# A change to a kernel

A Trainium2 kernel in Tile. Each change is traced through the code before it is run; then its result is given, and at the end why.

## The inputs

From the reference program:

~~~python
D_MODEL = 1024
BATCH = 1
SEQ = 512
DEPTH = 2
D_FF = 2816
PLE_DIM = 256
CONV_WIDTH = 3
CONV_CH = 512
S5_CH = 512
S5_GROUP = 16
S5_GROUPS = S5_CH // S5_GROUP
S5_STATE = 64
AB_IN = 3 * CONV_CH + S5_CH
N_HEADS = 8
HEAD_DIM = 128
N_KV_HEADS = 2
IDX_HEADS = 8
IDX_DIM = 64
TOPK_MAX = 256
Q_BLOCK = 128
C_SIZES = (N_HEADS * HEAD_DIM, N_KV_HEADS * HEAD_DIM, N_KV_HEADS * HEAD_DIM,
           IDX_HEADS * IDX_DIM, IDX_DIM, IDX_HEADS)
C_SPLITS = tuple(int(v) for v in np.cumsum(C_SIZES)[:-1])
C_IN = int(sum(C_SIZES))
ROPE_THETA = 500000.0
ROT_FRAC = 4
LN_EPS = 1e-5
DN_ALPHA = (2 * DEPTH) ** 0.25
DN_BETA = (8 * DEPTH) ** -0.25
N_EVEN = (DEPTH + 1) // 2
N_ODD = DEPTH // 2
kernel_name = 'hybrid_conv_s5_dsa_macaron_deepnorm'
~~~

The reference program's inputs, by name, type and shape:

~~~text
x: float32 [1, 512, 1024]
p: float32 [2, 1, 512, 256]
positions: int32 [1, 512]
ln_g: float32 [2, 3, 1024]
ln_b: float32 [2, 3, 1024]
ffn_w1: float32 [2, 2, 1024, 2816]
ffn_w3: float32 [2, 2, 1024, 2816]
ffn_w2: float32 [2, 2, 2816, 1024]
ple_w_proj: float32 [2, 256, 1024]
ple_w_gate: float32 [2, 1024, 1024]
ab_w_in: float32 [1, 1024, 2048]
ab_w_out: float32 [1, 1024, 1024]
conv_w: float32 [1, 3, 512]
s5_lam_re: float32 [1, 32, 64]
s5_lam_im: float32 [1, 32, 64]
s5_log_dt: float32 [1, 32]
s5_b_re: float32 [1, 32, 64, 16]
s5_b_im: float32 [1, 32, 64, 16]
s5_c_re: float32 [1, 32, 16, 64]
s5_c_im: float32 [1, 32, 16, 64]
s5_d: float32 [1, 512]
s5_w_glu: float32 [1, 512, 512]
s5_b_glu: float32 [1, 512]
c_w_in: float32 [1, 1024, 2120]
c_w_out: float32 [1, 1024, 1024]
~~~

## The kernel

This version passes the check below. Parts that the changes do not touch are left out, as marked.

~~~python
import math
from contextlib import ExitStack
import numpy as np
import concourse.bass as bass
import concourse.tile as tile
from concourse import mybir
from concourse._compat import with_exitstack
F = mybir.dt.float32
R = mybir.dt.float32r
I32 = mybir.dt.int32
AF = mybir.ActivationFunctionType
OP = mybir.AluOpType
P = 128
T = 512
HALF = T // 2
D = 1024
KD = D // P
FF = 2816
NF = FF // P
ALPHA = math.sqrt(2.0)
# ... lines 21 to 27 stand in the diff
FAR = -1.0e30
TOPK = 128
WI_SCALE = 8 ** -0.5 * 64 ** -0.5
QK_SCALE = P ** -0.5
def short_parts(x, n):
    out = []
    for _ in range(n):
        m, e = math.frexp(x)
        part = math.ldexp(math.floor(m * 256), e - 8)
        out.append(part)
        x -= part
# ... lines 39 to 49 stand in the diff
    def _load(self):
        i = self.loaded
        src = self.pieces[i]
        w = src.shape[-1]
        t = self.raw_pool.tile([P, WIDE], F, name="wraw", tag="wraw")
        self.nc.sync.dma_start(t[:, :w], src)
        self.raw[i] = (t, w)
        self.loaded += 1
    def _split(self):
# ... lines 59 to 61 left out
        t, w = self.raw.pop(i)
        hi = self.pool.tile([P, WIDE], R, name="whi", tag="whi")
        lo = self.pool.tile([P, WIDE], R, name="wlo", tag="wlo")
        self.nc.scalar.copy(hi[:, :w], t[:, :w])
        self.lo_engine.tensor_sub(lo[:, :w], t[:, :w], hi[:, :w].bitcast(F))
        self.got[i] = (hi, lo)
        self.split += 1
    def ahead(self):
        while self.loaded < min(self.n, self.freed + self.LOAD):
            self._load()
        while self.split < min(self.n, self.freed + self.SPLIT):
            self._split()
    def take(self):
        i = self.used
        while self.split <= i:
            self._split()
        self.used += 1
        return self.got.pop(i)
    def free(self, n=1):
        for _ in range(n):
            self.freed += 1
            self.ahead()
class Norm:
    def __init__(self, p, ln, h):
        self.p, self.ln, self.h = p, ln, h
        self.fwd, self.bk = {}, {}
        self.st = p.work.tile([P, 2, 2, 6], F, name="lnst")
    def banks(self, q):
        if q not in self.fwd:
            tag = "L" if q == 0 else ("U" if self.h == 0 else "D")
            self.fwd[q] = [self.p.bank(tag) for _ in range(2)]
        return self.fwd[q]
    def transposes(self, js):
        p = self.p
        for q in range(2):
            for j in js:
                t0 = self.h * HALF + q * P
                b = self.banks(q)[j // 4]
                p.nc.tensor.transpose(b[:, (j % 4) * P:(j % 4 + 1) * P], p.u[:, j, t0:t0 + P], p.ident)
# ... lines 101 to 111 stand in the diff
        v.tensor_scalar(y.bitcast(I32), y.bitcast(I32), -1.0, float(0x5F3759DF), op0=OP.mult, op1=OP.add)
        v.tensor_scalar(n, n, -0.5, None, op0=OP.mult)
        for _ in range(3):
            v.tensor_mul(z, y, y)
            v.tensor_mul(z, z, n)
            v.scalar_tensor_tensor(y, z, 1.5, y, op0=OP.add, op1=OP.mult)
        v.scalar_tensor_tensor(m, mv[:, :, 0], -1.0, y, op0=OP.mult, op1=OP.mult)
        self.y, self.m = y, m
        self.tn = [p.work.tile([P, D], F, name="tn", tag="t4") for _ in range(2)]
    def scale(self, c):
        nc = self.p.nc
        for q in range(2):
            o, i = self.tn[q][:, c * T:(c + 1) * T], self.banks(q)[c]
            y, m = self.y[:, q:q + 1], self.m[:, q:q + 1]
            if q == 0:
                nc.scalar.activation(o, i, AF.Identity, bias=m, scale=y)
            else:
                nc.vector.tensor_scalar(o, i, y, m, op0=OP.mult, op1=OP.add)
    def back(self, jp):
        p = self.p
        b = p.bank(("U", "L")[jp // 2] if self.h == 0 else ("L", "D")[jp // 2])
        self.bk[jp] = b
        for s in range(2):
            for q in range(2):
                p.nc.tensor.transpose(b[:, s * HALF + q * P:s * HALF + (q + 1) * P],
                                      self.tn[q][:, (2 * jp + s) * P:(2 * jp + s + 1) * P], p.ident)
    def out(self, jp):
        p, nc = self.p, self.p.nc
        cols = slice(self.h * HALF, (self.h + 1) * HALF)
        xh, xl = p.x
        for s in range(2):
# ... lines 143 to 170 stand in the diff
    def __init__(self, ctx, tc, a):
        self.ctx, self.tc, self.nc, self.a = ctx, tc, tc.nc, a
        nc = self.nc
        ctx.enter_context(tc.manual_schedule())
        self.keep = ctx.enter_context(tc.tile_pool(name="keep", bufs=1))
        self.work = ctx.enter_context(tc.tile_pool(name="work", bufs=2))
# ... lines 177 to 187 stand in the diff
        self.lnw = self.keep.tile([P, 6, 2, KD], F, name="lnw")
        self.bgs = None
        self.pending = None
    def bank(self, tag):
        return self.psum.tile([P, T], F, name=tag, tag=tag, bufs={"U": 4, "D": 2, "L": 2}[tag])
    def pair(self):
        return tuple(self.pairs.tile([P, KD, T], R, name=f"x{s}", tag=f"x{s}") for s in "hl")
    def bg(self, n=1):
        for _ in range(n):
            if self.bgs is not None and next(self.bgs, self) is self:
                self.bgs = None
    def bg_all(self):
        while self.bgs is not None:
            self.bg()
    def mm(self, out, w, x, ks, xs, cols, first=True, last=True):
        (wh, wl), (xh, xl) = w, x
        n = len(ks)
        for i, (k, xk) in enumerate(zip(ks, xs)):
            s = slice(k * P, (k + 1) * P)
            for j, (p, q) in enumerate(((wh, xh), (wh, xl), (wl, xh))):
# ... lines 208 to 213 stand in the diff
        self.mm(b, w, self.x, range(KD), range(KD), slice(0, T))
        self.ws.free()
        return b
    def group(self, done):
        ws = self.ws
        w = [ws.take() for _ in range(4)]
        p = [self.bank("U") for _ in range(4)]
        for h in range(2):
            cols = slice(h * HALF, (h + 1) * HALF)
            for m in range(0, 4, 2):
                for k in range(KD):
                    for q in (m, m + 1):
# ... lines 226 to 234 stand in the diff
        p = [self.bank("U") for _ in range(4)]
        for k in range(KD):
            for q in range(4):
                self.mm(p[q], w[q], self.x, [k], [k], slice(0, T), k == 0, k == KD - 1)
        for m in range(0, 4, 2):
            ws.free(2)
            done(m, p[m:m + 2])
    def split_pair(self, pair, j, src, lo=None):
        nc = self.nc
        hi, low = pair
        nc.scalar.copy(hi[:, j, :], src)
        (lo or nc.gpsimd).tensor_sub(low[:, j, :], src, hi[:, j, :].bitcast(F))
    def begin(self):
        nc, ws = self.nc, self.ws
        self.x = self.pair()
        ws._load()
        for k in range(KD):
            nc.sync.dma_start(self.u[:, k, :], self.a["x"][:, k, :])
            if k in (1, 3, 5):
                ws._load()
        nc.scalar.dma_start(self.lnw, self.a["lnw"])
        io = self.work.tile([P, P], I32, name="io", tag="t4")
        nc.gpsimd.iota(io, pattern=[[1, P]], base=0, channel_multiplier=-1)
        nc.vector.tensor_scalar(self.ident, io, 0.0, None, op0=OP.is_equal)
        ws._split()
        for k in range(KD):
            self.split_pair(self.x, k, self.u[:, k, :], nc.vector if k % 3 else nc.gpsimd)
            if k in (1, 3, 5):
                ws._split()
    def gate(self, pa, pb, g, i):
        nc = self.nc
        t = self.work.tile([P, 2, T], F, name="gt", tag="t4")
        nc.scalar.activation(t[:, 0], pa, AF.Silu)
        nc.vector.scalar_tensor_tensor(t[:, 1], t[:, 0], 0.5, pb, op0=OP.mult, op1=OP.mult)
        self.split_pair(g, i, t[:, 1])
    def ffn(self, ln, bg=0):
        ws = self.ws
        for c, (f0, f1) in enumerate(CHUNKS):
            g = self.pair()
            f = f0
            if c == 0:
                run = self.group if self.pending else self.group_whole
                run(lambda m, b: self.gate(b[0], b[1], g, m // 2))
                self.pending = None
# ... lines 279 to 287 left out
            if c < len(CHUNKS) - 1:
                for j in range(KD):
                    self.down(ws.take(), 0, g, range(n), j, c == 0)
                    ws.free()
                    self.bg(bg)
            else:
                self.bg_all()
                n -= TAIL
                per = KD // n
                for j in range(KD):
                    if j % per == 0:
                        w = ws.take()
                    self.down(w, (j % per) * n, g, range(n), j, False)
                    if j % per == per - 1:
                        ws.free()
                self.tail(g, n, ln)
    def down(self, w, k0, g, fs, j, first):
        d = self.bank("D")
        self.mm(d, w, g, range(k0, k0 + len(fs)), fs, slice(0, T))
        self.add_u(self.u[:, j, :], d, first)
    def add_u(self, u, d, first):
        if first:
            self.nc.vector.scalar_tensor_tensor(u, u, ALPHA, d, op0=OP.mult, op1=OP.add)
        else:
            self.nc.vector.tensor_add(u, u, d)
# ... lines 313 to 318 stand in the diff
            if h == 1:
                self.x = self.pair()
            for jp in range(4):
                d = self.bank("D")
                for s in range(2):
                    o = d[:, s * HALF:(s + 1) * HALF]
# ... lines 325 to 330 stand in the diff
                self.add_u(uu, d.rearrange("p (s t) -> p s t", s=2), False)
                if jp:
# ... lines 333 to 338 stand in the diff
        n, r, e = (pool.tile(shape, F, name=f"ex{s}", tag=f"e{s}") for s in "nre")
        c = pool.tile(shape, F, name="exc", tag="ec")
        v.tensor_scalar(c, x, -150.0, 100.0, op0=OP.max, op1=OP.min)
        v.tensor_scalar(n, c, 1.4426950408889634, ROUND, op0=OP.mult, op1=OP.add)
        yield
        v.tensor_scalar(n, n, ROUND, None, op0=OP.subtract)
        v.scalar_tensor_tensor(r, n, -0.693359375, c, op0=OP.mult, op1=OP.add)
        yield
        v.scalar_tensor_tensor(r, n, 2.12194440e-4, r, op0=OP.mult, op1=OP.add)
        v.tensor_scalar(n, n, -127.0, 128.0, op0=OP.max, op1=OP.min)
        yield
        v.tensor_scalar(n.bitcast(I32), n, 127.0, 8388608.0, op0=OP.add, op1=OP.mult)
        v.tensor_scalar(e, r, 1 / 5040, None, op0=OP.mult)
        yield
        for k in (720, 120, 24, 6, 2, 1):
            v.scalar_tensor_tensor(e, e, 1.0 / k, r, op0=OP.add, op1=OP.mult)
            yield
        v.scalar_tensor_tensor(out, e, 1.0, n, op0=OP.add, op1=OP.mult)
        yield
    def sin_cos(self, pool, sin, cos, x, shape):
        v = self.nc.vector
        n, r, q, s = (pool.tile(shape, F, name=f"sc{s}", tag=f"e{s}") for s in "nrec")
        src = x
        for big in (8192.0, 1.0):
            v.tensor_scalar(n, src, 1 / (math.pi * big), ROUND, op0=OP.mult, op1=OP.add)
# ... lines 364 to 366 left out
            for part in PI_PARTS:
                v.scalar_tensor_tensor(r, n, -part * big, src, op0=OP.mult, op1=OP.add)
                src = r
                yield
        v.tensor_scalar(s, n, 0.5, -0.25, op0=OP.mult, op1=OP.add)
        yield
        v.tensor_scalar(s, s, ROUND, ROUND, op0=OP.add, op1=OP.subtract)
        yield
        v.scalar_tensor_tensor(n, s, -2.0, n, op0=OP.mult, op1=OP.add)
        yield
        v.tensor_scalar(n, n, -2.0, 1.0, op0=OP.mult, op1=OP.add)
# ... lines 378 to 381 left out
        for out, k0 in ((sin, 15), (cos, 14)):
            v.tensor_scalar(out, q, (-1) ** (k0 // 2) / f(k0), None, op0=OP.mult)
            yield
            for k in range(k0 - 2, 1, -2):
                v.scalar_tensor_tensor(out, out, (-1) ** (k // 2) / f(k), q, op0=OP.add, op1=OP.mult)
                yield
        v.scalar_tensor_tensor(sin, sin, 1.0, r, op0=OP.add, op1=OP.mult)
# ... lines 389 to 391 left out
        v.scalar_tensor_tensor(cos, cos, 1.0, n, op0=OP.add, op1=OP.mult)
        yield
    def cmul(self, pool, out, a, b, shape, tag):
        v = self.nc.vector
        t = pool.tile(shape, F, name="cm", tag=tag)
# ... lines 397 to 401 left out
        t = pool.tile(shape, F, name="cm", tag=tag)
# ... lines 403 to 407 left out
    def s5_setup(self, es):
        nc, a = self.nc, self.a
        v = nc.vector
        pool = es.enter_context(self.tc.tile_pool(name="s5set", bufs=1))
        S = [P, 16]
        big = [pool.tile([P, 4096], F, name=f"big{i}", tag=f"big{i}") for i in range(2)]
# ... lines 414 to 418 left out
        t = {k: pool.tile(S, F, name=f"s5{k}") for k in
             ("dt", "mag", "th", "sn", "cs", "ar", "ai", "den", "fr", "fi", "x", "nr")}
# ... lines 421 to 428 left out
        yield from self.sin_cos(pool, t["sn"], t["cs"], t["th"], S)
        v.tensor_mul(t["ar"], t["mag"], t["cs"])
# ... lines 431 to 436 left out
        v.reciprocal(t["den"], t["den"])
        v.tensor_scalar(t["nr"], t["ar"], -1.0, None, op0=OP.add)
        yield
        for out, p, q, op in (("fr", "nr", "ai", OP.add), ("fi", "ai", "nr", OP.subtract)):
# ... lines 441 to 450 left out
        pt = [big[0][:, i * 2048:(i + 1) * 2048].rearrange("p (i k) -> p i k", k=P) for i in range(2)]
        tmp = big[1]
        e = [[pool.tile(S, F, name=f"e{i}{s}") for s in "ri"] for i in range(2)]
        def square(out, x):
# ... lines 455 to 457 left out
            v.scalar_tensor_tensor(out[1], x[0], 2.0, x[1], op0=OP.mult, op1=OP.mult)
        square(e[0], (t["cs"], t["sn"]))
# ... lines 460 to 462 left out
        v.memset(pt[0][:, :, 0:1], 1.0)
        v.memset(pt[1][:, :, 0:1], 0.0)
        cur, m = 1, 1
        while m < P:
            er, ei = (x[:, :, None].to_broadcast([P, 16, m]) for x in e[cur])
            lo = [x[:, :, 0:m] for x in pt]
            up = [x[:, :, m:2 * m] for x in pt]
# ... lines 470 to 487 left out
        packs = self.s5d = [self.dram.tile([P, 3584], F, name=f"s5d{i}") for i in range(4)]
        for f in range(4):
            for i in range(2):
                nc.gpsimd.dma_start(packs[f][:, i * 512:(i + 1) * 512].rearrange("p (q k) -> p q k", k=P),
                                    pt[i][:, 4 * f:4 * f + 4, :])
            yield
        C = [P, 16, 16]
# ... lines 495 to 504 stand in the diff
                rows = slice(64 * half, 64 * half + 64)
                o = dst[rows, :, 16 * half:16 * half + 16]
                if sign is None:
                    v.tensor_copy(o, src[rows])
# ... lines 509 to 532 stand in the diff
        cc = [[pool.tile(C, F, name=f"bb{i}{s}") for s in "ri"] for i in range(2)]
        c0 = [pool.tile([P, 16, 32], F, name=f"c0{s}") for s in "ri"]
        for s in range(2):
            nc.gpsimd.memset(c0[s], 0.0)
            v.tensor_copy(cc[0][s], bc[:, 2 + s])
            yield
        diagonal(c0[0], cc[0][0])
        yield
        diagonal(c0[1], cc[0][1], -1.0)
        yield
        for d in range(4):
            yield from self.cmul(pool, cc[1 - d % 2], ca, cc[d % 2], C, "cm")
            diagonal(CB[:, 0, :, d, :], cc[1 - d % 2][0])
            yield
            diagonal(CB[:, 1, :, d, :], cc[1 - d % 2][1], -1.0)
            yield
        yield
        for f in range(4):
            for r in range(2):
                nc.gpsimd.dma_start(packs[f][:, 2048 + r * 512:2048 + (r + 1) * 512],
                                    CB[:, r, 4 * f:4 * f + 4].rearrange("p i t c -> p (i t c)"))
        KB = big[0][:, :2048].rearrange("p (f d c) -> p f d c", f=4, d=4)
        nc.gpsimd.memset(KB, 0.0)
        yield
        pk = self.bank("L")
        for i in range(16):
# ... lines 559 to 568 stand in the diff
        for q in range(4):
            rows = slice(32 * q, 32 * q + 32)
            nc.scalar.copy(KB[rows, :, :, 32 * q:32 * q + 32],
                           pk[rows].rearrange("p (f d c) -> p f d c", f=4, d=4))
            yield
        for f in range(4):
            nc.gpsimd.dma_start(packs[f][:, 3072:3584], KB[:, f].rearrange("p d c -> p (d c)"))
        yield
    def mixer_ab(self, ln):
        nc, ws, a = self.nc, self.ws, self.a
        v = nc.vector
        es = ExitStack()
        pool = es.enter_context(self.tc.tile_pool(name="ab", bufs=1))
        small = pool.tile([P, 20], F, name="small")
# ... lines 583 to 588 stand in the diff
        def load(f):
            packs[f] = pool.tile([P, 3584], F, name="pack", tag="pack", bufs=2)
            nc.sync.dma_start(packs[f], self.s5d[f])
        load(0)
# ... lines 593 to 625 stand in the diff
                    v.tensor_tensor_scan(x, self.s5r[:, 4 * f + q:4 * f + q + 1].to_broadcast([P, P]), x, 0.0,
                                         op0=OP.mult, op1=OP.add)
            h = pool.tile([P, 2, 4, P + 2], F, name="hz", tag="hz", bufs=2)
            hz[f] = h
            nc.gpsimd.memset(h[:, :, :, 0:1], 0.0)
            t1 = self.work.tile([P, 2, T], F, name="m1", tag="t4")
            t2 = self.work.tile([P, 2, T], F, name="m2", tag="t4")
            v.tensor_mul(t1[:, 0], zz[:, 0], c)
            nc.gpsimd.tensor_mul(t1[:, 1], zz[:, 1], s)
            nc.gpsimd.tensor_mul(t2[:, 0], zz[:, 0], s)
            v.tensor_mul(t2[:, 1], zz[:, 1], c)
            t1, t2 = (t.rearrange("p r (q k) -> p r q k", q=4) for t in (t1, t2))
            v.tensor_sub(h[:, 0, :, 1:P + 1], t1[:, 0], t1[:, 1])
            nc.gpsimd.tensor_add(h[:, 1, :, 1:P + 1], t2[:, 0], t2[:, 1])
        def output(f):
# ... lines 641 to 647 stand in the diff
                                 start=d == 0, stop=False, skip_group_check=True)
            h = hz.pop(f)
            for t in range(4):
                for r in range(2):
                    for q in range(4):
# ... lines 653 to 659 stand in the diff
            self.split_pair(Y, 4 + f, z[:, f])
            if f + 2 < 4:
                load(f + 2)
        conv = {}
        def hc(ct):
            b = self.whole()
            conv[ct] = pool.tile([P, T], F, name="hc")
            nc.scalar.copy(conv[ct], b)
        def gc(ct):
            b = self.whole()
            uu = pool.tile([P, T + 2], F, name="uu")
            vv = pool.tile([P, T], F, name="vv")
            nc.gpsimd.memset(uu[:, 0:2], 0.0)
            v.tensor_mul(uu[:, 2:], conv[ct], b)
            conv[ct] = vv
            v.tensor_scalar(vv, uu[:, 0:T], cw[:, ct, 0:1], None, op0=OP.mult)
            for j in (1, 2):
                v.scalar_tensor_tensor(vv, uu[:, j:j + T], cw[:, ct, j:j + 1], vv, op0=OP.mult, op1=OP.add)
        def gb(ct):
            b = self.whole()
            vv = conv.pop(ct)
# ... lines 681 to 688 left out
        for i in range(2):
            w = ws.take()
            for s in range(2):
                b = self.bank("U")
                self.mm(b, w, Y, range(4 * s, 4 * s + 4), range(4, 8), slice(0, T))
                banks.append(b)
            ws.free()
        for f in range(4):
            t = self.work.tile([P, 2, T], F, name="gl", tag="t4")
            nc.scalar.activation(t[:, 0], banks[f], AF.Sigmoid, bias=bglu[:, f:f + 1])
            v.tensor_mul(t[:, 1], t[:, 0], z[:, f])
            self.split_pair(Y, 4 + f, t[:, 1])
        for j in range(KD):
            if j % 2 == 0:
                w = ws.take()
            self.down(w, (j % 2) * 4, Y, range(4), j, True)
            if j % 2:
                ws.free()
        self.tail(Y, 4, ln)
        es.close()
    def rope_setup(self, pool):
# ... lines 710 to 721 left out
        for i in range(2):
            sin, cos = self.rope[i]
            v.tensor_scalar(ang, pf, cst[:, i:i + 1], None, op0=OP.mult)
            yield
            yield from self.sin_cos(pool, sin, cos, ang, S)
            v.tensor_scalar(sin, sin, cst[:, 2 + i:3 + i], None, op0=OP.mult)
            yield
    def turn(self, x, i):
        nc = self.nc
        sin, cos = self.rope[i]
        rows = slice(0, 32 if i == 0 else P)
        mask = [(r + 16) % 32 if i == 0 else (r ^ 8 if r < 16 else r) for r in range(32)]
        sh = self.work.tile([P, 2, T], F, name="sh", tag="t4")
        nc.vector.stream_shuffle(sh[rows, 0], x[rows], mask)
        nc.vector.tensor_mul(sh[rows, 0], sh[rows, 0], sin[rows])
        nc.gpsimd.tensor_mul(sh[rows, 1], x[rows], cos[rows])
        nc.gpsimd.tensor_add(x[rows], sh[rows, 0], sh[rows, 1])
    def mixer_dsa(self, ln):
        nc, ws = self.nc, self.ws
        v = nc.vector
        es = ExitStack()
        pool = es.enter_context(self.tc.tile_pool(name="dsa", bufs=1))
        qi = pool.tile([P, 4, T], F, name="qi", tag="wide", bufs=2)
        ki = pool.tile([P, T], F, name="ki")
        q = pool.tile([P, 8, T], F, name="q")
        k = pool.tile([P, 2, T], F, name="k")
        vs = pool.tile([P, 4, 2 * P], F, name="vs")
        wi = pool.tile([P, 4, 8], F, name="wi")
        bias = [pool.tile([P, (i + 1) * P], F, name=f"bias{i}") for i in range(4)]
        nc.gpsimd.memset(bias[0], 0.0)
        nc.gpsimd.affine_select(bias[0], bias[0], pattern=[[-1, P]], compare_op=OP.is_ge, fill=FAR,
                                base=0, channel_multiplier=1)
# ... lines 754 to 775 stand in the diff
            sc = bias[i]
            for h in range(8):
                rows = slice(64 * (h % 2), 64 * (h % 2) + 64)
                b = self.bank("DL"[h % 2])
                nc.tensor.matmul(b[:, :n], lhsT=qi[rows, h // 2, i * P:(i + 1) * P], rhs=ki[rows, :n],
                                 start=True, stop=True)
                r = pool.tile([P, T], F, name="relu", bufs=2)
                nc.scalar.activation(r[:, :n], b[:, :n], AF.Relu)
                if h == 0:
                    v.tensor_scalar(sc, r[:, :n], wi[:, i, h:h + 1], None, op0=OP.mult)
                else:
                    v.scalar_tensor_tensor(sc, r[:, :n], wi[:, i, h:h + 1], sc, op0=OP.mult, op1=OP.add)
            nc.gpsimd.affine_select(sc[:, i * P:], sc[:, i * P:], pattern=[[-1, P]], compare_op=OP.is_ge,
                                    fill=NEG, base=0, channel_multiplier=1)
            m8 = pool.tile([P, 8], F, name="m8", bufs=2)
            for _ in range(TOPK // 8):
                v.max(m8, sc)
                v.match_replace(sc, in_to_replace=m8, in_values=sc, imm_value=TAKEN)
            v.tensor_scalar(sc, sc, -3.2e38, FAR, op0=OP.is_gt, op1=OP.mult)
# ... lines 795 to 800 left out
        choose(3)
        for h in range(4, 8):
            have(q[:, h], self.whole(), 0)
        O = self.pair()
        pr = {}
# ... lines 806 to 825 stand in the diff
                for r in range(4):
                    nc.tensor.transpose(b[:, r * P:(r + 1) * P], pt[:, r, c * P:(c + 1) * P], self.ident)
                tt = pool.tile([P, T], F, name="relu", bufs=2)
                nc.scalar.copy(tt, b)
                nc.tensor.matmul(o, lhsT=vs[:, c, g * P:(g + 1) * P], rhs=tt, start=c == 0, stop=c == i)
            oo = [x[:, 4 * g:4 * g + 4, i * P:(i + 1) * P] for x in O]
            o = o.rearrange("p (r t) -> p r t", r=4)
            nc.scalar.copy(oo[0], o)
            v.tensor_sub(oo[1], o, oo[0].bitcast(F))
        steps = [(i, g) for i in range(4) for g in range(2)]
# ... lines 836 to 842 stand in the diff
            if j % 2 == 0:
                w = ws.take()
            self.down(w, (j % 2) * 4, O, range(4), j, True)
            if j % 2:
                ws.free()
        self.tail(O, 4, ln)
        es.close()
    def embed_load(self, layer, es):
        nc = self.nc
        pool = es.enter_context(self.tc.tile_pool(name=f"ple{layer}", bufs=1))
        pt = pool.tile([P, 2, T], F, name="pt")
        nc.gpsimd.dma_start(pt, self.a["p"][layer])
        pp = tuple(pool.tile([P, 2, T], R, name=f"p{s}") for s in "hl")
        for j in range(2):
            self.split_pair(pp, j, pt[:, j])
        self.pp_in = pp
        self.pp = pool.tile([P, KD, T], F, name="pp")
    def embed(self, last):
        nc, ws = self.nc, self.ws
        v = nc.vector
        for j in range(KD):
            if j % 4 == 0:
                w = ws.take()
            b = self.bank("U")
            self.mm(b, w, self.pp_in, range((j % 4) * 2, (j % 4) * 2 + 2), range(2), slice(0, T))
            if j % 4 == 3:
# ... lines 869 to 874 stand in the diff
            b = self.whole()
            t = self.work.tile([P, 2, T], F, name="pl", tag="t4")
            nc.scalar.activation(t[:, 0], b, AF.Sigmoid)
            v.tensor_mul(t[:, 1], t[:, 0], self.pp[:, j])
            v.tensor_add(self.u[:, j], self.u[:, j], t[:, 1])
# ... lines 880 to 884 left out
def tiles_of(w):
    k, m = w.shape
    return list(w.reshape(k // P, P, m // P, P).transpose(2, 1, 0, 3).reshape(m // P, P, k))
def cut_rows(w, k0, k1):
    k, m = w.shape
    n = 8 // (k1 - k0)
    w = w.reshape(k // P, P, m // P, P)[k0:k1].transpose(1, 2, 0, 3)
    return [w[:, j:j + n].reshape(P, 1024) for j in range(0, m // P, n)]
def pieces_ffn(w1, w3, w2):
    out = []
    a = [tiles_of(w) for w in (w1, w3)]
    for c, (f0, f1) in enumerate(CHUNKS):
        for f in range(f0, f1):
            out += [a[0][f], a[1][f]]
        if c < len(CHUNKS) - 1:
            out += cut_rows(w2, f0, f1)
        else:
            out += cut_rows(w2, f0, f1 - TAIL) + cut_rows(w2, f1 - TAIL, f1)
    return out
def pieces_ab(w_in, w_glu, w_out):
    t = tiles_of(w_in)
# ... lines 906 to 909 left out
def pieces_ple(wp, wg):
    return cut_rows(wp, 0, 2) + tiles_of(wg)
def features(x):
    t, d = x.shape
    return np.ascontiguousarray(x.T.reshape(d // P, P, t).transpose(1, 0, 2))
def s5_layout(lam_re, lam_im, log_dt, b_re, b_im, c_re, c_im):
    def states(x):
        return x.reshape(16, P).T
    prm = np.stack([states(lam_re), states(lam_im), states(np.repeat(log_dt[:, None], 64, 1))], 1)
    bc = [x.reshape(16, P, 16).transpose(1, 0, 2) for x in (b_re, b_im)]
# ... lines 920 to 932 stand in the diff
    out = np.zeros((P, 4), np.float32)
    for i, (dim, size) in enumerate(((32, P), (16, 64))):
        half = dim // 2
        inv = (500000.0 ** (-np.arange(0, dim, 2, dtype=np.float32) / dim)).astype(np.float32)
        for at in range(0, P, size):
            out[at:at + dim, i] = np.concatenate([inv, inv])
            out[at:at + half, 2 + i] = -1.0
            out[at + half:at + dim, 2 + i] = 1.0
    return out
@with_exitstack
def trunk(ctx, tc, a):
    p = Program(ctx, tc, a)
# ... lines 945 to 956 left out
    pool = es.enter_context(tc.tile_pool(name="rope", bufs=1))
    p.rope = [[pool.tile([P, T], F, name=f"rope{i}{s}") for s in "sc"] for i in range(2)]
    tmp = ExitStack()
    p.bgs = p.rope_setup(tmp.enter_context(tc.tile_pool(name="ropetmp", bufs=1)))
# ... lines 961 to 969 left out
def device_inputs(z):
    w1, w3, w2 = z["ffn_w1"], z["ffn_w3"], z["ffn_w2"]
    pieces = []
    for i in range(2):
        pieces += pieces_ffn(w1[i, 0], w3[i, 0], w2[i, 0])
# ... lines 975 to 981 stand in the diff
    s5p, s5bc = s5_layout(*(z["s5_" + n][0] for n in ("lam_re", "lam_im", "log_dt", "b_re", "b_im", "c_re", "c_im")))
    small = np.concatenate([columns(z["s5_d"][0]), columns(z["s5_b_glu"][0]),
# ... lines 984 to 1003 stand in the diff
    got = np.asarray(r.results[0]["out"])
    return np.ascontiguousarray(got.transpose(2, 1, 0).reshape(1, T, D))
~~~

## The check

Each version is built for the chip and then run in the instruction-level simulator with its race detector on. The run must end, and the outputs must be finite and agree with the reference within bounds. A version can fail by a data race, a semaphore race, a deadlock, NaN or inf, wrong values, a read of memory that it has not written, or a refusal by the build. The simulator fills memory that was never written with NaN and refuses most reads of bytes that still belong to an earlier tile. Tile gives a tile its slot at its first write; tiles of one tag take their slots in the order in which the code first writes them, while other ready work may be reordered; a deadlock over slots is found when the kernel is built. The race detector takes semaphore waits and drains, with what follows from them, as order. Queue order serves between TensorE's matmuls and transposes, except in the row-tile case below; on another engine it does not order a compute instruction's write after an earlier compute instruction's read, whatever the distance. It also counts as data races, when nothing orders them, two engines on one PSUM bank and 32-partition quadrant, reads included; two matmuls from different row tiles of one tiling mode into one bank and quadrant; and two Pool instructions in which different Q7 cores both read or both write the same 16 partitions, the cores being counted from each operand's start partition. A wait on an engine's compute instruction covers its earlier compute instructions. Most reads of SBUF or PSUM bytes last written under another tensor's name are refused, padding included.

## Change 1, to the kernel above

~~~diff
--- before.py
+++ after.py
@@ -21,7 +21,7 @@
 EPS = 1e-5
 CHUNKS = ((0, 8), (8, 16), (16, 22))
 TAIL = 4
-WIDE = 1056
+WIDE = 1024
 ROUND = 12582912.0
 NEG = -3.0e38
 TAKEN = -3.39e38
@@ -39,11 +39,11 @@
     return out + [float(np.float32(x))]
 PI_PARTS = short_parts(math.pi, 4)
 class Stream:
-    LOAD, SPLIT = 6, 3
+    LOAD, SPLIT = 6, 4
     def __init__(self, nc, ctx, tc, pieces):
         self.nc, self.pieces, self.n = nc, pieces, len(pieces)
-        self.raw_pool = ctx.enter_context(tc.tile_pool(name="wraw", bufs=4))
-        self.pool = ctx.enter_context(tc.tile_pool(name="wsplit", bufs=4))
+        self.raw_pool = ctx.enter_context(tc.tile_pool(name="wraw", bufs=3))
+        self.pool = ctx.enter_context(tc.tile_pool(name="wsplit", bufs=5))
         self.raw, self.got = {}, {}
         self.loaded = self.split = self.used = self.freed = 0
         self.lo_engine = nc.vector
@@ -101,11 +101,13 @@
     def stats(self, c):
         for q in range(2):
             self.p.nc.vector.bn_stats(self.st[:, q, c, :], self.banks(q)[c])
+    def variance(self):
+        p, v = self.p, self.p.nc.vector
+        self.mv = p.work.tile([P, 2, 2], F, name="lnmv")
+        for q in range(2):
+            v.bn_aggr(self.mv[:, q, :], self.st[:, q])
     def rstd(self):
-        p, v = self.p, self.p.nc.vector
-        mv = p.work.tile([P, 2, 2], F, name="lnmv")
-        for q in range(2):
-            v.bn_aggr(mv[:, q, :], self.st[:, q])
+        p, v, mv = self.p, self.p.nc.vector, self.mv
         n, y, z, m = (p.work.tile([P, 2], F, name=f"ln{s}") for s in "nyzm")
         v.tensor_scalar(n, mv[:, :, 1], EPS, None, op0=OP.add)
         v.tensor_scalar(y.bitcast(I32), n.bitcast(I32), 1, None, op0=OP.logical_shift_right)
@@ -143,28 +145,34 @@
             j = 2 * jp + s
             b = self.bk[jp][:, s * HALF:(s + 1) * HALF]
             gam, bet = (p.lnw[:, self.ln, i, j:j + 1] for i in range(2))
-            if s:
+            if jp % 2:
                 nc.scalar.activation(p.u[:, j, cols], b, AF.Identity, bias=bet, scale=gam)
             else:
                 nc.vector.tensor_scalar(p.u[:, j, cols], b, gam, bet, op0=OP.mult, op1=OP.add)
         js = slice(2 * jp, 2 * jp + 2)
         nc.scalar.copy(xh[:, js, cols], p.u[:, js, cols])
-        nc.gpsimd.tensor_sub(xl[:, js, cols], p.u[:, js, cols], xh[:, js, cols].bitcast(F))
+        (nc.gpsimd if jp % 2 else nc.vector).tensor_sub(
+            xl[:, js, cols], p.u[:, js, cols], xh[:, js, cols].bitcast(F))
     def step(self, i):
         if i == 0:
             self.transposes((6, 7))
             self.stats(1)
+            self.variance()
+        elif i == 4:
+            self.back(0)
+            self.back(1)
+        elif i == 5:
+            self.back(2)
+            self.back(3)
+    def after(self, i):
+        if i == 1:
             self.rstd()
             self.scale(0)
             self.scale(1)
         elif i == 4:
-            self.back(0)
-            self.back(1)
             self.out(0)
             self.out(1)
         elif i == 5:
-            self.back(2)
-            self.back(3)
             self.out(2)
             self.out(3)
 class Program:
@@ -177,11 +185,10 @@
         self.psum = ctx.enter_context(tc.tile_pool(name="psum", bufs=1, space=bass.MemoryType.PSUM))
         self.dram = ctx.enter_context(tc.tile_pool(name="dram", bufs=1, space=bass.MemoryType.DRAM))
         self.pairs = ctx.enter_context(tc.tile_pool(name="pairs", bufs=2))
-        wts, wv = a["wts"], a["wv"]
+        wts = a["wts"]
         pieces = [wts[i] for i in range(wts.shape[0])]
-        at = a["wv_at"]
-        if at is not None:
-            pieces = pieces[:at] + [wv[0], wv[1]] + pieces[at:]
+        if a["narrow"] is not None:
+            pieces[a["narrow"]] = pieces[a["narrow"]][:, :64]
         self.ws = Stream(nc, ctx, tc, pieces)
         self.u = self.keep.tile([P, KD, T], F, name="u")
         self.ident = self.keep.tile([P, P], F, name="ident")
@@ -208,6 +215,14 @@
                 self.nc.tensor.matmul(out, lhsT=p[:, s], rhs=q[:, xk, cols],
                                       start=first and i == 0 and j == 0,
                                       stop=last and i == n - 1 and j == 2)
+    def token_major(self, out, w, n, t):
+        per = KD // len(w)
+        for k in range(KD):
+            c = slice((k % per) * n, (k % per + 1) * n)
+            xh, xl = (x[:, k, t * P:(t + 1) * P] for x in self.x)
+            wh, wl = (x[:, c] for x in w[k // per])
+            for j, (x, y) in enumerate(((xh, wh), (xh, wl), (xl, wh))):
+                self.nc.tensor.matmul(out, lhsT=x, rhs=y, start=k == 0 and j == 0, stop=k == KD - 1 and j == 2)
     def whole(self):
         w = self.ws.take()
         b = self.bank("U")
@@ -226,9 +241,11 @@
                         self.mm(p[q][:, cols], w[q], self.x, [k], [k], cols, k == 0, k == KD - 1)
                     if h == 0 and k % 2:
                         self.pending.step(2 * m + k // 2)
+                        self.pending.after(2 * m + k // 2)
                 if h:
                     ws.free(2)
                     done(m, p[m:m + 2])
+            ws.lo_engine = self.nc.vector
     def group_whole(self, done):
         ws = self.ws
         w = [ws.take() for _ in range(4)]
@@ -313,6 +330,7 @@
     def tail(self, g, g0, ln):
         ws, u = self.ws, self.u
         w = [ws.take() for _ in range(4)]
+        ws.lo_engine = self.nc.gpsimd
         lns = [Norm(self, ln, h) for h in range(2)]
         for h in range(2):
             cols = slice(h * HALF, (h + 1) * HALF)
@@ -325,6 +343,8 @@
                     self.mm(o, w[jp], g, range(s * TAIL, (s + 1) * TAIL), range(g0, g0 + TAIL), cols)
                     if h == 1:
                         lns[0].step(2 * jp + s)
+                        if s == 0:
+                            lns[0].after(2 * jp)
                 if h == 1:
                     ws.free()
                 uu = u[:, 2 * jp:2 * jp + 2, cols]
@@ -333,6 +353,8 @@
                     lns[h].transposes((2 * jp - 2, 2 * jp - 1))
                 if jp == 2:
                     lns[h].stats(0)
+                if h == 1:
+                    lns[0].after(2 * jp + 1)
         self.pending = lns[1]
     def exp_of(self, pool, out, x, shape):
         v = self.nc.vector
@@ -495,10 +517,11 @@
         ca = [x[:, :, None].to_broadcast(C) for x in (t["ar"], t["ai"])]
         cf = [x[:, :, None].to_broadcast(C) for x in (t["fr"], t["fi"])]
         bb = [[pool.tile(C, F, name=f"bb{i}{s}") for s in "ri"] for i in range(2)]
-        bd = [[pool.tile([P, 16, 32], F, name=f"bd{i}{s}") for s in "ri"] for i in range(2)]
-        for i in range(2):
-            for s in range(2):
-                nc.gpsimd.memset(bd[i][s], 0.0)
+        b0 = [pool.tile([P, 16, 32], F, name=f"b0{s}") for s in "ri"]
+        for s in range(2):
+            nc.gpsimd.memset(b0[s], 0.0)
+        bd = big[1].rearrange("p (r i t c) -> p r i t c", r=2, i=16, t=4)
+        nc.gpsimd.memset(big[1], 0.0)
         yield
         def diagonal(dst, src, sign=None):
             for half in range(2):
@@ -509,24 +532,26 @@
                 else:
                     v.tensor_scalar(o, src[rows], sign, None, op0=OP.mult)
         yield from self.cmul(pool, bb[0], cf, (bc[:, 0], bc[:, 1]), C, "cm")
-        SB = big[0].rearrange("p (f t r s) -> p f t r s", f=4, t=4, r=2)
+        for s in range(2):
+            diagonal(b0[s], bb[0][s])
+            yield
         for d in range(4):
-            dst = bd[0] if d == 0 else bd[1]
             for s in range(2):
-                diagonal(dst[s], bb[d % 2][s])
-                yield
-            yield
-            for s in range(2):
-                b = self.bank("L")
-                for f in range(4):
-                    nc.tensor.transpose(b[:, f * P:(f + 1) * P],
-                                        dst[s][:, 4 * f:4 * f + 4, :].rearrange("p q c -> p (q c)"), self.ident)
-                nc.scalar.copy(SB[:, :, 3 - d, s, :], b.rearrange("p (f s) -> p f s", f=4))
+                diagonal(bd[:, s, :, 3 - d, :], bb[d % 2][s])
                 yield
             if d < 3:
                 yield from self.cmul(pool, bb[1 - d % 2], ca, bb[d % 2], C, "cm")
+        yield
+        SB = big[0].rearrange("p (f r q s) -> p f r q s", f=4, r=2, q=4)
         for f in range(4):
-            nc.gpsimd.dma_start(packs[f][:, 1024:2048], SB[:, f].rearrange("p t r s -> p (t r s)"))
+            for s in range(2):
+                b = self.bank("L")
+                for q in range(4):
+                    nc.tensor.transpose(b[:, q * P:(q + 1) * P],
+                                        bd[:, s, 4 * f + q].rearrange("p t c -> p (t c)"), self.ident)
+                nc.scalar.copy(SB[:, f, s], b.rearrange("p (q s) -> p q s", q=4))
+                yield
+            nc.gpsimd.dma_start(packs[f][:, 1024:2048], SB[:, f].rearrange("p r q s -> p (r q s)"))
         yield
         CB = big[1].rearrange("p (r i t c) -> p r i t c", r=2, i=16, t=4)
         nc.gpsimd.memset(big[1], 0.0)
@@ -559,10 +584,10 @@
             f, q = divmod(i, 4)
             o = pk[32 * q:32 * q + 32, f * P:(f + 1) * P]
             for r in range(2):
-                nc.tensor.matmul(o[:, 32:], lhsT=bd[0][r][:, i, :], rhs=CB[:, r, i, 0:3, :].rearrange("p t c -> p (t c)"),
+                nc.tensor.matmul(o[:, 32:], lhsT=b0[r][:, i, :], rhs=CB[:, r, i, 0:3, :].rearrange("p t c -> p (t c)"),
                                  start=r == 0, stop=r == 1, tile_position=(0, 32 * q), skip_group_check=True)
             for r in range(2):
-                nc.tensor.matmul(o[:, :32], lhsT=bd[0][r][:, i, :], rhs=c0[r][:, i, :],
+                nc.tensor.matmul(o[:, :32], lhsT=b0[r][:, i, :], rhs=c0[r][:, i, :],
                                  start=r == 0, stop=r == 1, tile_position=(0, 32 * q), skip_group_check=True)
             if q == 3:
                 yield
@@ -583,6 +608,7 @@
         nc.gpsimd.dma_start(small, a["abs"])
         skip, bglu, cw = small[:, 0:4], small[:, 4:8], small[:, 8:20].rearrange("p (c j) -> p c j", j=3)
         us = pool.tile([P, 4, 4, P], F, name="us")
+        ut = {}
         z = pool.tile([P, 4, T], F, name="z")
         Y = self.pair()
         packs = {}
@@ -593,33 +619,36 @@
         load(1)
         def have_u(m, b):
             for i in range(2):
-                nc.scalar.copy(us[:, m + i], b[i].rearrange("p (k t) -> p t k", t=4))
+                f = m + i
+                x = b[i].rearrange("p (k t) -> p t k", t=4)
+                nc.scalar.copy(us[:, f], x)
+                ut[f] = pool.tile([P, 4, P], F, name="ut", bufs=2)
+                for q in range(4):
+                    for t in range(4):
+                        (nc.scalar.copy if t % 2 else nc.vector.tensor_copy)(
+                            ut[f][32 * t:32 * t + 32, q, :], us[32 * q:32 * q + 32, f, t, :])
         self.group(have_u)
         self.pending = None
         hz = {}
         def states(f):
             pk = packs[f]
-            SB = pk[:, 1024:2048].rearrange("p (t r s) -> p t r s", t=4, r=2)
-            b = [self.bank(t) for t in "DLDL"]
+            SB = pk[:, 1024:2048].rearrange("p (r q s) -> p r q s", r=2, q=4)
+            b = [self.bank("D") for _ in range(2)]
+            uu = ut.pop(f)
             for r in range(2):
-                for t in range(4):
-                    for q in range(4):
-                        rows = slice(32 * q, 32 * q + 32)
-                        nc.tensor.matmul(b[q][:, r * P:(r + 1) * P], lhsT=SB[rows, t, r, :],
-                                         rhs=us[rows, f, t, :], start=t == 0, stop=t == 3)
-            cs = pk[:, 0:1024].rearrange("p (r q k) -> p r q k", r=2, q=4)
+                for q in range(4):
+                    nc.tensor.matmul(b[r][:, q * P:(q + 1) * P], lhsT=SB[:, r, q, :], rhs=uu[:, q, :],
+                                     start=True, stop=True)
             c, s = pk[:, 0:512], pk[:, 512:1024]
-            t1 = self.work.tile([P, 4, 2, P], F, name="m1", tag="t4")
-            t2 = self.work.tile([P, 4, 2, P], F, name="m2", tag="t4")
+            t1 = self.work.tile([P, 2, T], F, name="m1", tag="t4")
+            t2 = self.work.tile([P, 2, T], F, name="m2", tag="t4")
             zz = pool.tile([P, 2, T], F, name="zz")
-            for q in range(4):
-                x = b[q][:, :2 * P].rearrange("p (r k) -> p r k", r=2)
-                v.tensor_mul(t1[:, q], x, cs[:, :, q, :])
-                v.tensor_mul(t2[:, q, 0], x[:, 1], cs[:, 0, q, :])
-                v.tensor_mul(t2[:, q, 1], x[:, 0], cs[:, 1, q, :])
-            zq = zz.rearrange("p r (q k) -> p r q k", q=4)
-            nc.gpsimd.tensor_add(zq[:, 0], t1[:, :, 0], t1[:, :, 1])
-            nc.gpsimd.tensor_sub(zq[:, 1], t2[:, :, 0], t2[:, :, 1])
+            v.tensor_mul(t1[:, 0], b[0], c)
+            v.tensor_mul(t1[:, 1], b[1], s)
+            nc.gpsimd.tensor_add(zz[:, 0], t1[:, 0], t1[:, 1])
+            v.tensor_mul(t2[:, 0], b[1], c)
+            v.tensor_mul(t2[:, 1], b[0], s)
+            nc.gpsimd.tensor_sub(zz[:, 1], t2[:, 0], t2[:, 1])
             for r in range(2):
                 for q in range(4):
                     x = zz[:, r, q * P:(q + 1) * P]
@@ -641,7 +670,7 @@
             pk = packs.pop(f)
             CB = pk[:, 2048:3072].rearrange("p (r i t c) -> p r i t c", r=2, i=4, t=4)
             KB = pk[:, 3072:3584].rearrange("p (d c) -> p d c", d=4)
-            b = self.bank("U")
+            b = self.bank("L")
             u = us[:, f].rearrange("p t k -> p (t k)")
             for d in range(4):
                 nc.tensor.matmul(b[:, d * P:], lhsT=KB[:, d, :], rhs=u[:, :(4 - d) * P],
@@ -653,7 +682,7 @@
                         nc.tensor.matmul(b[32 * q:32 * q + 32, t * P:(t + 1) * P], lhsT=CB[:, r, q, t, :],
                                          rhs=h[:, r, q, 0:P], start=False,
                                          stop=t == 3 and r == 1, tile_position=(0, 32 * q), skip_group_check=True)
-            y = pool.tile([P, T], F, name="y")
+            y = self.work.tile([P, T], F, name="y", tag="t4")
             v.scalar_tensor_tensor(y, u, skip[:, f:f + 1], b, op0=OP.mult, op1=OP.add)
             nc.scalar.activation(z[:, f].rearrange("p (k t) -> p t k", t=4), y.rearrange("p (t k) -> p t k", t=4),
                                  AF.Gelu_apprx_tanh)
@@ -754,22 +783,26 @@
         def have(dst, b, i):
             nc.scalar.copy(dst, b)
             self.turn(dst, i)
+        w = [None]
+        def weigh(ts):
+            if w[0] is None:
+                w[0] = ws.take()
+            for t in ts:
+                b = self.bank("L")
+                self.token_major(b[:, :8], w, 8, t)
+                nc.scalar.activation(wi[:, t], b[:, :8], AF.Copy, scale=WI_SCALE)
+        weigh((0, 1))
         self.group(lambda m, b: [have(qi[:, m + i], b[i], 1) for i in range(2)])
         self.pending = None
+        weigh((2, 3))
+        ws.free()
         have(ki, self.whole(), 1)
         ws.lo_engine = nc.gpsimd
-        w = [ws.take() for _ in range(2)]
+        w2 = [ws.take() for _ in range(2)]
         for t in range(4):
             b = self.bank("U")
-            for kk in range(KD):
-                c = slice((kk % 4) * 264, (kk % 4 + 1) * 264)
-                xh, xl = (x[:, kk, t * P:(t + 1) * P] for x in self.x)
-                wh, wl = (x[:, c] for x in w[kk // 4])
-                for j, (x, y) in enumerate(((xh, wh), (xh, wl), (xl, wh))):
-                    nc.tensor.matmul(b[:, :264], lhsT=x, rhs=y, start=kk == 0 and j == 0,
-                                     stop=kk == KD - 1 and j == 2)
+            self.token_major(b[:, :256], w2, 256, t)
             nc.scalar.copy(vs[:, t], b[:, :256])
-            nc.scalar.activation(wi[:, t], b[:, 256:264], AF.Copy, scale=WI_SCALE)
         ws.free(2)
         def choose(i):
             n = (i + 1) * P
@@ -806,20 +839,26 @@
         def scores(i, g):
             n = (i + 1) * P
             pt = pool.tile([P, 4, T], F, name="pt", tag="wide", bufs=2)
-            pr[i, g] = pt
+            m, s = (pool.tile([P, 4], F, name=x, bufs=2) for x in ("mx", "sm"))
+            pr[i, g] = pt, s
             for r in range(4):
                 b = self.bank("U")
                 nc.tensor.matmul(b[:, :n], lhsT=q[:, 4 * g + r, i * P:(i + 1) * P], rhs=k[:, g, :n],
                                  start=True, stop=True)
-                m, s = (pool.tile([P, 1], F, name=x, bufs=4) for x in ("mx", "sm"))
+                v.tensor_tensor_reduce(pt[:, r, :n], b[:, :n], bias[i], 1.0, FAR, op0=OP.add, op1=OP.max,
+                                       accum_out=m[:, r:r + 1])
+            v.tensor_scalar(m, m, -QK_SCALE, None, op0=OP.mult)
+            for r in range(4):
                 x = pt[:, r, :n]
-                v.tensor_tensor_reduce(x, b[:, :n], bias[i], 1.0, FAR, op0=OP.add, op1=OP.max, accum_out=m)
-                v.tensor_scalar(m, m, -QK_SCALE, None, op0=OP.mult)
-                nc.scalar.activation(x, x, AF.Exp, bias=m, scale=QK_SCALE, accum_out=s)
-                v.reciprocal(s, s)
-                v.tensor_scalar(x, x, s, None, op0=OP.mult)
+                nc.scalar.activation(x, x, AF.Exp, bias=m[:, r:r + 1], scale=QK_SCALE, accum_out=s[:, r:r + 1])
+        def normal(i, g):
+            pt, s = pr[i, g]
+            v.reciprocal(s, s)
+            for r in range(4):
+                x = pt[:, r, :(i + 1) * P]
+                v.tensor_scalar(x, x, s[:, r:r + 1], None, op0=OP.mult)
         def values(i, g):
-            pt = pr.pop((i, g))
+            pt, _ = pr.pop((i, g))
             o = self.bank("D")
             for c in range(i + 1):
                 b = self.bank("L")
@@ -836,7 +875,9 @@
         for n, s in enumerate(steps):
             scores(*s)
             if n:
+                normal(*steps[n - 1])
                 values(*steps[n - 1])
+        normal(*steps[-1])
         values(*steps[-1])
         ws.lo_engine = v
         for j in range(KD):
@@ -869,6 +910,7 @@
                 ws.free()
             self.pending.step(j)
             nc.scalar.copy(self.pp[:, j], b)
+            self.pending.after(j)
         self.pending = None
         new = None if last else self.pair()
         for j in range(KD):
@@ -920,13 +962,15 @@
     bc += [x.transpose(0, 2, 1).reshape(16, P, 16).transpose(1, 0, 2) for x in (c_re, c_im)]
     return np.ascontiguousarray(prm), np.ascontiguousarray(np.stack(bc, 1))
 def pieces_dsa(w_in, w_out):
-    ki = w_in[:, 1536 + 512:1536 + 576]
-    out = tiles_of(w_in[:, 1536:2048]) + tiles_of(np.concatenate([ki, ki], 1))
+    ki = w_in[:, 2048:2112]
+    def rows(w):
+        return w.reshape(-1, P, w.shape[1]).transpose(1, 0, 2).reshape(P, -1)
+    wi = np.zeros((P, WIDE), np.float32)
+    wi[:, :64] = rows(w_in[:, 2112:2120])
+    out = [wi] + tiles_of(w_in[:, 1536:2048]) + tiles_of(np.concatenate([ki, ki], 1))
+    out += [rows(w_in[:512, 1280:1536]), rows(w_in[512:, 1280:1536])]
     out += tiles_of(w_in[:, 1024:1280]) + tiles_of(w_in[:, :1024])
     return out + cut_rows(w_out, 0, 4) + cut_rows(w_out, 4, 8)
-def values_dsa(w_in):
-    w = np.concatenate([w_in[:, 1280:1536], w_in[:, 2112:2120]], 1)
-    return np.ascontiguousarray(w.reshape(2, 4, P, 264).transpose(0, 2, 1, 3).reshape(2, P, WIDE))
 def columns(x):
     return x.reshape(-1, P).T
 def rope_constants():
@@ -975,7 +1019,7 @@
         if i == 0:
             pieces += pieces_ab(z["ab_w_in"][0], z["s5_w_glu"][0], z["ab_w_out"][0])
         else:
-            at = len(pieces) + 5
+            narrow = len(pieces)
             pieces += pieces_dsa(z["c_w_in"][0], z["c_w_out"][0])
         pieces += pieces_ffn(w1[i, 1], w3[i, 1], w2[i, 1])
         pieces += pieces_ple(z["ple_w_proj"][i], z["ple_w_gate"][i])
@@ -984,20 +1028,20 @@
                             z["conv_w"][0].reshape(3, 4, P).transpose(2, 1, 0).reshape(P, 12)], 1)
     lnw = np.stack([z["ln_g"].reshape(6, KD, P), z["ln_b"].reshape(6, KD, P)], 1).transpose(3, 0, 1, 2)
     c = np.ascontiguousarray
-    return at, {
-        "wts": np.stack(pieces), "wv": values_dsa(z["c_w_in"][0]), "x": features(z["x"][0]),
+    return narrow, {
+        "wts": np.stack(pieces), "x": features(z["x"][0]),
         "p": np.stack([features(z["p"][i, 0]) for i in range(2)]), "pos": c(z["positions"][0].astype(np.int32)),
         "lnw": c(lnw), "abs": c(small), "s5p": s5p, "s5bc": s5bc, "ropec": rope_constants(),
     }
 def kernel(**inputs):
     import concourse.bacc as bacc
     from concourse.bass_utils import run_bass_kernel_spmd
-    at, arrays = device_inputs({k: np.asarray(v) for k, v in inputs.items()})
+    narrow, arrays = device_inputs({k: np.asarray(v) for k, v in inputs.items()})
     nc = bacc.Bacc("TRN2", target_bir_lowering=False, num_devices=1)
     a = {n: nc.dram_tensor(n, x.shape, mybir.dt.from_np(x.dtype), kind="ExternalInput").ap()
          for n, x in arrays.items()}
     a["out"] = nc.dram_tensor("out", (P, KD, T), F, kind="ExternalOutput").ap()
-    a["wv_at"] = at
+    a["narrow"] = narrow
     with tile.TileContext(nc) as tc:
         trunk(tc, a)
     r = run_bass_kernel_spmd(nc, [arrays], core_ids=[0])
~~~

### Trace

1. Hunks in order.
 - `WIDE` 1056→1024; `SPLIT` 3→4; wraw bufs 4→3; wsplit bufs 4→5.
 - Norm: `variance()` is split from `rstd()`. `out` picks engines by `jp % 2`. `step` keeps transposes, stats, variance and backs; `after` holds rstd, scale and out.
 - Pieces: `wv` is gone and `narrow` cuts one piece to 64 columns.
 - `token_major` is added. `group` and `tail` gain `after` calls and set `lo_engine`.
 - s5_setup: `b0` is added, `bd` becomes a view of `big[1]`, and `SB` is laid out (f r q s).
 - mixer_ab: `ut` bufs 2; states use two D banks; output uses an L bank; `y` moves to tag t4.
 - mixer_dsa: `weigh` on L banks before and after the group; values are 256 wide.
 - scores: [P,4] `mx`/`sm`; `normal`. embed: `after(j)`. Host: `pieces_dsa`, narrow.

2. Stream. In steady state a free loads to freed+6 and then splits to freed+4, so at most 3 raw tiles are live against 3 slots. `begin` issues four loads before `ws._split()`. Does load 3 block for ever? It waits on split 0, which sits on ScalarE and VectorE behind the lnw DMA issue and the identity (from iota). Neither needs anything after load 3 on the sync queue, so it drains.

3. Split slots in mixer_dsa: wi plus four group pieces make 5 tiles, 5 slots. `ws.free(2)` at m=0 counts wi as freed though it is still needed, and splits piece 5. Pieces 1 and 2 are finished by then, and the allocator draws from a free pool, so piece 5 takes one of theirs.

4. Narrow piece: `w` = 64, so hi[:, :64] and lo[:, :64] are written. `token_major` with len(w)=1, n=8 reads (k%8)*8 up to 64: all written. With two pieces, per=4 and n=256, the reads end at 1024. Host `rows` gives [P, 8*8] and [P, 4*256], matching. The order wi, qi×4, ki, v×2 matches the takes.

5. s5 states. `bd[:, s, :, 3-d, :]` transposed for one q puts (t c) on partitions. `ut[f][32*t:32*t+32, q]` receives `us[32*q:..., f, t]`, the same (t, c) order, and all 16 blocks are written. K=128 sums over t. `bd` is read before `big[1]` is memset again for CB, and the overlap is tracked on the same tile. `b0` replaces `bd[0]` in the pk matmuls and is written before them. Values are preserved.

6. scores: `pr` carries `s`; `normal(n-1)` comes after scores(n), and two slots of sm cover two live steps. Each exp writes its own column before the reciprocal. Engine operands are ordinary.

7. tail, L banks (2 slots), with h=1. At the end of jp=0, `lns[0].after(1)` scales and frees lns[0]'s forward L banks. At jp=1, `lns[h].transposes((0, 1))` calls `banks(0)`, tag "L", and writes the first one: lns[1] now holds one L slot until its scale, which runs in the later group.

8. jp=2, s=0: step(4) does back(0), back(1) on U; after(4) does out(0), out(1). s=1: `lns[0].step(5)` does back(2), back(3). For h=0 the tag is `("U", "L")[jp // 2]`, so both want L. Only one L slot is open: back(2) gets it and back(3) must wait until back(2)'s bank is read by out(2).

9. Was this so before? Yes, but `step(5)` then issued out(2) right after back(3), ahead of the rest of jp=2, so VectorE and ScalarE could reach out(2) while TensorE waited. The question is what now stands ahead of out(2).

10. The rest of jp=2 in the new code after `ws.free()`, in order:
 - `self.add_u(...)` on VectorE, needing only d.
 - `lns[h].transposes((2, 3))` on TensorE, after back(3).
 - `lns[h].stats(0)` on VectorE, which reads lns[1]'s bank 0 and so needs transposes (2,3).
 - `lns[0].after(2 * jp + 1)`, that is out(2), out(3).
 
 out(2) has jp even, so its reads of the bank are `nc.vector.tensor_scalar`, queued behind stats(0).

11. The ring: back(3) on TensorE waits for the L slot; the slot waits for out(2) on VectorE; out(2) stands behind stats(0); stats(0) waits for transposes (2,3); these stand behind back(3). The kernel enters `tc.manual_schedule()`. With each engine in code order the ring does not open. Running transposes (2,3) ahead of back(3), or out(2) ahead of stats(0), would open it. Both are ready work in data terms, so this depends on manual scheduling keeping code order.

12. Second place: mixer_dsa `weigh((0, 1))`. The preceding ffn's tail leaves `pending` = lns[1]. Its `fwd[0]` holds both L banks: [0] written at jp=1, [1] at jp=3 by transposes (4,5). weigh's `self.bank("L")` is written on TensorE before `self.group`. Both L banks are released only by `scale` in `pending.after(1)`, which needs `transposes((6, 7))` from step(0), later on TensorE. Is another L slot available? bufs is 2, so none. This closes a ring inside TensorE's order alone, reached after the first tail.

13. group's own steps: back(0), back(1) on L for h=1 follow `after(1)`, and out(0), out(1) follow `after(4)`. back(2), back(3) use D, whose two banks are free after scale. Sound. embed: step then `after(j)`, with the copy of b between; b comes from U and no norm stage waits on it. Sound.

14. mixer_ab: states use two D banks after the pending norm is cleared. output writes one L bank, free by then. `y` on t4 is written and read within output. The order of the calls is left out; nothing printed closes a ring there.

15. Space: the weight tiles go from 12·4224 = 50688 to 13·4096 = 53248 bytes, up 2560. In mixer_ab `ut` adds 4096 and `y` gives back 2048. The total cannot be formed from the printed lines.

16. Weighing: data and layouts hold. Two independent bank rings appear when engines keep code order: in every tail at jp=2 of h=1, and at weigh before the group. The tail's is met first, at the first ffn, and would be found while slots are assigned at the build. The remaining doubt is whether manual scheduling lets ready TensorE work pass a blocked write. The forecast is a deadlock over L banks.

Verdict before the run: it deadlocks (chance of passing: 21 in 100).

### Result

The version deadlocked.

~~~text
DeadlockException: Deadlock detected!
Tile L_2955 (needed by I-2956, InstMatmult from kernel.py::138) is waiting for a slot of tag 'L' (without tag= or offset=, a tile's tag is its name) of pool 'psum' (bufs=2); all of that tag's slots are held by L_2899, L_2950.
Tile wraw_3248 (needed by I-3249, InstDMACopy from kernel.py::55) is waiting for a slot of tag 'wraw' (without tag= or offset=, a tile's tag is its name) of pool 'wraw' (bufs=3); all of that tag's slots are held by wraw_2892, wraw_2960, wraw_3006.
If the tiles on a line above must be live at the same time, raise bufs= for their tag or give some of them another tag.
  line 1045, in kernel: with tile.TileContext(nc) as tc:
~~~

## Trying a fix

Steps 8 to 11 found it: L_2955 is `back(3)`'s bank (line 138), L_2950 `back(2)`'s, L_2899 the second norm's; wraw_3248 is fallout. A repair must issue `out(2)` before `stats(0)`. Step 12's ring needs U banks; four early `ut` tiles exceed two slots, so `states` fills them.

~~~diff
--- before.py
+++ after.py
@@ -352,8 +352,8 @@
                 if jp:
                     lns[h].transposes((2 * jp - 2, 2 * jp - 1))
+                if h == 1:
+                    lns[0].after(2 * jp + 1)
                 if jp == 2:
                     lns[h].stats(0)
-                if h == 1:
-                    lns[0].after(2 * jp + 1)
         self.pending = lns[1]
     def exp_of(self, pool, out, x, shape):
@@ -609,5 +609,4 @@
         skip, bglu, cw = small[:, 0:4], small[:, 4:8], small[:, 8:20].rearrange("p (c j) -> p c j", j=3)
         us = pool.tile([P, 4, 4, P], F, name="us")
-        ut = {}
         z = pool.tile([P, 4, T], F, name="z")
         Y = self.pair()
@@ -623,9 +622,4 @@
                 x = b[i].rearrange("p (k t) -> p t k", t=4)
                 nc.scalar.copy(us[:, f], x)
-                ut[f] = pool.tile([P, 4, P], F, name="ut", bufs=2)
-                for q in range(4):
-                    for t in range(4):
-                        (nc.scalar.copy if t % 2 else nc.vector.tensor_copy)(
-                            ut[f][32 * t:32 * t + 32, q, :], us[32 * q:32 * q + 32, f, t, :])
         self.group(have_u)
         self.pending = None
@@ -635,5 +629,9 @@
             SB = pk[:, 1024:2048].rearrange("p (r q s) -> p r q s", r=2, q=4)
             b = [self.bank("D") for _ in range(2)]
-            uu = ut.pop(f)
+            uu = pool.tile([P, 4, P], F, name="ut", bufs=2)
+            for q in range(4):
+                for t in range(4):
+                    (nc.scalar.copy if t % 2 else nc.vector.tensor_copy)(
+                        uu[32 * t:32 * t + 32, q, :], us[32 * q:32 * q + 32, f, t, :])
             for r in range(2):
                 for q in range(4):
@@ -789,5 +787,5 @@
                 w[0] = ws.take()
             for t in ts:
-                b = self.bank("L")
+                b = self.bank("U")
                 self.token_major(b[:, :8], w, 8, t)
                 nc.scalar.activation(wi[:, t], b[:, :8], AF.Copy, scale=WI_SCALE)
~~~

`out(2)` now needs only `back(2)`, so its reads free the slot for `back(3)`. Before the group the norm holds L and D but no U. In `states`, each `ut` is filled and consumed before the next, so `ut[3]` cannot block VectorE ahead of the products that free D banks. No bytes are added. The left-out call order of `mixer_ab`, which the deadlock may have hidden, remains the risk. Chance of passing: 77 in 100.

The patched version passed the check.

The run confirms the three moves together: `out(2)` ahead of `stats(0)`, U banks in `weigh`, and `ut` filled in `states`. No hunk was tested alone, and the patched version was not run on a chip. The word "must" in the try is too strict: by step 11, issuing `transposes` (2, 3) ahead of `back(3)` would also open the ring of the tail, though that was not run. The patch cures the fault for the check. It gives up having the `ut` copies issued inside `self.group(have_u)`, where they could overlap the group. The forecast's doubt about the left-out calls did not come true.

## Why change 1 failed

The rule is slot counting plus code order per engine under `tc.manual_schedule()`; it comes from the code and the message. Before the change, `step(5)` issued `out(2)` and `out(3)` directly after `back(3)`, ahead of `stats(0)`, and that order protected the L slots.

The same rule applies to `ut`: a tile's slot returns only after its last reader.

On a chip. The build stops while the instructions are being ordered, so no program exists and nothing reaches a chip.

The trace in hindsight. Steps 8 to 11 decided it, and their ring holds. The result settles the doubt in step 16: ready TensorE work does not pass the blocked write.

Step 12's second ring was not run, since the message stops earlier; the patched version does not have it.

Step 14's "nothing printed closes a ring there" overlooks `ut`. `have_u` writes four tiles into two slots before any `states` call reads one. VectorE's copies into `ut[3]` wait for the matmuls of `states(1)`. These need a D bank that VectorE's products of `states(0)` free, and those products stand behind the copies. No run showed this ring. Step 15 forms no total.

To carry over. When the reads that release a PSUM bank are moved later in code order, list on each engine what now stands ahead of them, and check whether any of it waits on work queued behind the write that needs that slot. Count tiles still held by the other norm against the tag's `bufs`. Do the same for an SBUF tile that a callback fills for a reader issued after the whole group.
